# A change to a kernel

A Trainium2 kernel in Tile. Each change is traced through the code before it is run; then its result is given, and at the end why.

## The inputs

From the reference program:

~~~python
D_MODEL = 1024
BATCH = 1
SEQ = 1024
DEPTH = 2
CHUNK = 64
Q_BLOCK = 128
A_HEADS = 8
A_HEAD_DIM = 64
A_WIDTH = A_HEADS * A_HEAD_DIM
IDX_HEADS = 8
IDX_DIM = 64
TOPK_MAX = 256
B_WIDTH = 512
B_GROUPS = 8
SHORT_CONV = 3
C_WIDTH = 512
POOL_WINDOWS = (2, 4, 8, 16)
C_GROUPS = len(POOL_WINDOWS)
C_GROUP_DIM = C_WIDTH // C_GROUPS
D_HEADS = 8
D_NOPE = 64
D_ROPE = 32
D_V = 64
Q_LORA = 384
KV_LORA = 256
ROPE_BASE = 10000.0
D_FF = 2816
FFN_CONV = 3
LN_EPS = 1e-5
RMS_EPS = 1e-6
DN_ALPHA = (2 * DEPTH) ** 0.25
DN_BETA = (8 * DEPTH) ** -0.25
NEG = -1e30
EVEN_SIZES = (A_WIDTH, A_WIDTH, A_WIDTH, IDX_HEADS * IDX_DIM, IDX_DIM, IDX_HEADS,
              B_WIDTH, B_WIDTH, B_WIDTH)
EVEN_IN = sum(EVEN_SIZES)
EVEN_OUT = A_WIDTH + B_WIDTH
ODD_SIZES = (C_WIDTH, Q_LORA, KV_LORA, D_ROPE)
ODD_IN = sum(ODD_SIZES)
ODD_OUT = C_WIDTH + D_HEADS * D_V
N_EVEN = (DEPTH + 1) // 2
N_ODD = DEPTH // 2
kernel_name = "hybrid_streaming_dsa_shortconv_pool_mla"
~~~

The reference program's inputs, by name, type and shape:

~~~text
x: float32 [1, 1024, 1024]
c: float32 [1, 1024]
ada_w: float32 [2, 1024, 6144]
ada_b: float32 [2, 6144]
ln_mix_g: float32 [2, 1024]
ln_mix_b: float32 [2, 1024]
ln_ffn_g: float32 [2, 1024]
ln_ffn_b: float32 [2, 1024]
ev_w_in: float32 [1, 1024, 3656]
ev_conv_w: float32 [1, 3, 512]
ev_w_out: float32 [1, 1024, 1024]
od_w_in: float32 [1, 1024, 1184]
pool_w: float32 [1, 4, 128, 128]
pool_scale: float32 [1, 512]
q_norm_g: float32 [1, 384]
w_uq: float32 [1, 384, 768]
kv_norm_g: float32 [1, 256]
w_ukv: float32 [1, 256, 1024]
od_w_out: float32 [1, 1024, 1024]
ffn_w_up: float32 [2, 1024, 5632]
ffn_conv_w: float32 [2, 3, 5632]
ffn_w_down: float32 [2, 2816, 1024]
~~~

## The kernel

This version passes the check below. Parts that the changes do not touch are left out, as marked.

~~~python
import numpy as np
from contextlib import ExitStack
import concourse.bass as bass
import concourse.tile as tile
from concourse import mybir
from concourse._compat import with_exitstack
F32 = mybir.dt.float32
F32R = mybir.dt.float32r
I32 = mybir.dt.int32
BF16 = mybir.dt.bfloat16
AF = mybir.ActivationFunctionType
ALU = mybir.AluOpType
AX = mybir.AxisListType
PSUM = bass.MemoryType.PSUM
P = 128
D = 1024
S = 1024
KD = D // P
HALF = 512
DEPTH = 2
D_FF = 2816
NPAIR = D_FF // P
GRP = NPAIR // 2
ALPHA = (2 * DEPTH) ** 0.25
LN_EPS = 1e-5
RMS_EPS = 1e-6
TOPK = 256
BIG = 1e30
LOWEST = -3e38
NEGMASK = -float(2 ** 100)
NH = 8
AHEAD = 600
def _tiles(w, cols):
    w = np.asarray(w)
    k = w.shape[0] // P
    return np.ascontiguousarray(
        w[:, cols].reshape(k, P, -1).transpose(1, 0, 2).reshape(P, -1)
    )
def _chan(v):
    v = np.asarray(v)
    return np.ascontiguousarray(v.reshape(-1, P).T)
# ... lines 42 to 171 left out
def trunk(ctx, tc, t, out):
    nc = tc.nc
    V, A, G, T = nc.vector, nc.scalar, nc.gpsimd, nc.tensor
    def pool(name, bufs=1, side="left", space=None):
        if space is not None:
            return tc.tile_pool(name=name, bufs=bufs, space=space, reuse_waits="tile")
        return tc.tile_pool(name=name, bufs=bufs, side=side, reuse_waits="tile")
    cpool = ctx.enter_context(pool("const"))
    wpool = ctx.enter_context(pool("w", bufs=3))
    mm = ctx.enter_context(pool("mm", bufs=4, space=PSUM))
    dram = ctx.enter_context(tc.tile_pool(name="dram", bufs=1, space=bass.MemoryType.DRAM))
    ctx.enter_context(tc.manual_schedule(engines={mybir.EngineType.PE}))
    clock = [0.0]
    later = []
    def spend(us):
        clock[0] += us
    def defer(delay, fn):
        later.append((clock[0] + delay, len(later), fn))
        later.sort(key=lambda e: e[0])
    def tick():
        while later and later[0][0] <= clock[0]:
            later.pop(0)[2]()
    def drain():
        while later:
            later.pop(0)[2]()
    def load(dst, src, eng=None):
        (eng or nc.sync).dma_start(dst, src)
    def const(name, shape, dt=F32, src=None):
        c = cpool.tile(shape, dt, name=name)
        load(c, t[src or name])
        return c
    def bank(name):
        return mm.tile([P, HALF], F32, tag="mm", name=name)
    aux = [None]
    def bank2(name):
        return aux[0].tile([P, S], F32, tag="s", name=name)
    def bank_aux(name):
        return aux[0].tile([P, HALF], F32, tag="aux", name=name)
    def half(hf):
        return slice(hf * HALF, (hf + 1) * HALF)
    def split(hi, lo, src, lo_eng="dve"):
        A.copy(hi, src)
        (V if lo_eng == "dve" else G).tensor_tensor(lo, src, hi.bitcast(F32), ALU.subtract)
    def fetch(src, name):
        raw = wpool.tile([P, 1024], F32, tag="raw", name=f"raw_{name}", bufs=2)
        load(raw[:, : src.shape[-1]], src)
        return raw
    def divide(raw, n, name, lo_eng="dve"):
        hi = wpool.tile([P, 1024], F32R, tag="whi", name=f"whi_{name}")
        lo = wpool.tile([P, 1024], F32R, tag="wlo", name=f"wlo_{name}")
        split(hi[:, :n], lo[:, :n], raw[:, :n], lo_eng=lo_eng)
        return hi[:, :n], lo[:, :n]
    def weights(src, name, lo_eng="dve"):
        raw = fetch(src, name)
        with tc.high_priority(offset=AHEAD):
            return divide(raw, src.shape[-1], name, lo_eng)
    def mm3(ps, w, x, start, stop):
        (wh, wl), (xh, xl) = w, x
        T.matmul(ps, lhsT=wh, rhs=xh, start=start, stop=False)
        T.matmul(ps, lhsT=wh, rhs=xl, start=False, stop=False)
        T.matmul(ps, lhsT=wl, rhs=xh, start=False, stop=stop)
        spend(3 * max(ps.shape[-1], 60) / 2400.0)
    def project(ps, w, m, xs):
        n = len(xs)
        for k in range(n):
            o = slice(k * m, (k + 1) * m)
            mm3(ps, (w[0][:, o], w[1][:, o]), xs[k], k == 0, k == n - 1)
        tick()
    ident = const("ident", [P, P], src="c_id")
    ones_d = cpool.tile([P, P], F32, name="ones_d")
    V.memset(ones_d, 1.0 / D)
    ones = cpool.tile([P, 2], F32, name="ones")
    V.memset(ones, 1.0)
    ones_r = cpool.tile([P, 2], F32R, name="ones_r")
    V.tensor_copy(ones_r, ones)
    cT = const("cT", [P, KD])
    ada_b = const("ada_b", [P, 96])
    ln = const("ln", [P, 8 * DEPTH * 4])
    cond = cpool.tile([P, KD], F32, name="cond")
    A.activation(cond, cT, AF.Silu)
    eps_ln = cpool.tile([P, 1], F32, name="eps_ln")
    V.memset(eps_ln, LN_EPS)
    eps_rms = cpool.tile([P, 1], F32, name="eps_rms")
    V.memset(eps_rms, RMS_EPS)
    mod = [cpool.tile([P, 6, KD], F32, name=f"mod{l}") for l in range(DEPTH)]
    def columns(hi, lo, n):
        ps = bank("cs")
        for j in range(n):
            for x in (hi, lo):
                T.matmul(
                    ps[:, 2 * j : 2 * j + 2],
                    lhsT=x[:, j * P : (j + 1) * P],
                    rhs=ones_r,
                    start=x is hi,
                    stop=x is lo,
                )
        spend(0.06 * n)
        return ps[:, : 2 * n].rearrange("p (a b) -> p a b", b=2)[:, :, 0]
    def set_mod(l, part, c0, c1, ps):
        o = l * 48 + part * 8
        m_ = mod[l][:, part, c0:c1]
        V.tensor_tensor(m_, ps, ada_b[:, o + c0 : o + c1], ALU.add)
        if part % 3:
            V.tensor_scalar(m_, m_, 1.0, None, ALU.add)
    def modulation(tp, l, part, c, delay, bufs=1):
        acc = tp.tile([P, HALF], F32, tag="mod_acc", name="mod_acc", bufs=bufs)
        for k in range(KD):
            raw = tp.tile([P, HALF + 2], F32, tag="u", name="mod_raw", bufs=3 * bufs)[:, :HALF]
            load(raw, t["ada_w"][l, part, c, k])
            if k == 0:
                V.tensor_scalar(acc, raw, cond[:, 0:1], None, ALU.mult)
            else:
                V.scalar_tensor_tensor(acc, raw, cond[:, k : k + 1], acc, ALU.mult, ALU.add)
        hi = tp.tile([P, HALF], F32R, tag="mod_hi", name="mod_hi", bufs=bufs)
        lo = tp.tile([P, HALF], F32R, tag="mod_lo", name="mod_lo", bufs=bufs)
        split(hi, lo, acc)
        defer(delay, lambda: set_mod(l, part, 4 * c, 4 * c + 4, columns(hi, lo, 4)))
    def lnp(which, l):
        o = (which * DEPTH + l) * 8
        return ln[:, o : o + 8]
    def affine(name, l, mix, ml, mp):
        g, b = (lnp(0, l), lnp(1, l)) if mix else (lnp(2, l), lnp(3, l))
        f = cpool.tile([P, 4, KD], F32, name=name)
        V.tensor_scalar(f[:, 0], g, ALPHA, None, ALU.mult)
        V.tensor_scalar(f[:, 1], b, ALPHA, None, ALU.mult)
        V.tensor_tensor(f[:, 2], g, mod[ml][:, mp + 1], ALU.mult)
        V.tensor_tensor(f[:, 3], b, mod[ml][:, mp + 1], ALU.mult)
        V.tensor_tensor(f[:, 3], f[:, 3], mod[ml][:, mp], ALU.add)
        return f
    xa_dram = dram.tile([2, KD, P, HALF], F32, name="xa_dram")
    class Stream:
        def __init__(self, name, norm=True):
            self.s = ExitStack()
            hp = self.s.enter_context(pool(f"h_{name}", side="right"))
            self.t = [hp.tile([P, 2, KD, HALF], F32R, name=f"h_{name}_{i}") for i in range(2)]
            if norm:
                self.r = self.s.enter_context(pool(f"r_{name}", bufs=10, side="right"))
                self.tmp = self.s.enter_context(pool(f"ln_{name}", bufs=2, side="right"))
        def xs(self, hf):
            return [(self.t[hf][:, 0, k], self.t[hf][:, 1, k]) for k in range(KD)]
        def close(self):
            self.s.close()
    class Norm:
        def __init__(self, st, hf, gate, first=False):
            self.st, self.hf, self.gate, self.first = st, hf, gate, first
            self.r = [None] * KD
            self.acc = st.tmp.tile([P, HALF], F32, tag="acc", name="ln_acc")
        def residual(self, dt, ps):
            xa = self.st.tmp.tile([P, HALF], F32, tag="xa", name="xa")
            if self.first:
                load(xa, t["xT"][dt, :, half(self.hf)])
                G.tensor_scalar(xa, xa, ALPHA, 0.0, ALU.mult, ALU.add)
            else:
                load(xa, xa_dram[self.hf, dt])
            self.r[dt] = self.st.r.tile([P, HALF], F32, tag="r", name="r")
            self.gated(dt, ps, xa)
        def more(self, dt, ps):
            self.gated(dt, ps, self.r[dt])
        def gated(self, dt, ps, x):
            with tc.high_priority(offset=AHEAD):
                V.scalar_tensor_tensor(
                    self.r[dt], ps, self.gate[:, dt : dt + 1], x, ALU.mult, ALU.add
                )
        def add(self, dt):
            if dt == 1:
                G.tensor_tensor(self.acc, self.r[0], self.r[1], ALU.add)
            elif dt > 1:
                G.tensor_tensor(self.acc, self.acc, self.r[dt], ALU.add)
        def finish(self, f, h, dst=None, after=None):
            self.f, self.h, self.dst, self.after = f, h, dst, after
            defer(3.0, self.mean)
        def mean(self):
            r, tmp = self.r, self.st.tmp
            mean = bank_aux("ln_mean")
            T.matmul(mean, lhsT=ones_d, rhs=self.acc, start=True, stop=True)
            spend(0.85)
            acc = [tmp.tile([P, HALF], F32, tag=f"sq{e}", name="ln_sq", bufs=1) for e in range(2)]
            for dt in range(KD):
                V.tensor_tensor(r[dt], r[dt], mean, ALU.subtract)
                e = dt % 2
                if dt < 2:
                    A.activation(acc[e], r[dt], AF.Square)
                else:
                    sq = tmp.tile([P, HALF], F32, tag="sq", name="sq")
                    A.activation(sq, r[dt], AF.Square)
                    (G if e else V).tensor_tensor(acc[e], acc[e], sq, ALU.add)
            self.sq = acc
            defer(9.0, self.var)
        def var(self):
            r, tmp, f, hf = self.r, self.st.tmp, self.f, self.hf
            var = bank_aux("ln_var")
            for e in range(2):
                T.matmul(var, lhsT=ones_d, rhs=self.sq[e], start=e == 0, stop=e == 1)
            spend(1.7)
            rstd = tmp.tile([P, HALF], F32, tag="acc", name="rstd")
            A.activation(rstd, var, AF.Sqrt, bias=eps_ln)
            V.reciprocal(rstd, rstd)
            for dt in range(KD):
                V.tensor_tensor(r[dt], r[dt], rstd, ALU.mult)
                xo = tmp.tile([P, HALF], F32, tag="xo", name="xo")
                A.activation(
                    xo, r[dt], AF.Identity, bias=f[:, 1, dt : dt + 1], scale=f[:, 0, dt : dt + 1]
                )
                if self.h is None:
                    load(self.dst[dt, :, half(hf)], xo)
                    continue
                load(xa_dram[hf, dt], xo)
                h32 = tmp.tile([P, HALF], F32, tag="h32", name="h32")
                G.tensor_scalar(
                    h32, r[dt], f[:, 2, dt : dt + 1], f[:, 3, dt : dt + 1], ALU.mult, ALU.add
                )
                split(self.h.t[hf][:, 0, dt], self.h.t[hf][:, 1, dt], h32)
            if self.after is not None:
                self.after()
    class Early:
        def __init__(self, wsrc, k0, gate, first, ysplit, pool):
            self.pool = pool
            self.wsrc, self.k0, self.gate, self.first, self.ysplit = wsrc, k0, gate, first, ysplit
            self.steps = [(0, dt) for dt in range(KD)]
            self.loaded, self.ready = [], []
        def fetch(self):
            if not self.steps:
                return
            hf, dt = self.steps.pop(0)
            raw = self.pool.tile([P, 1024], F32, tag="raw", name=f"raw_{self.wsrc}_e", bufs=2)
            load(raw[:, :HALF], t[self.wsrc][dt][:, self.k0 * P : (self.k0 + 4) * P])
            load(raw[:, HALF:], t["xT"][dt, :, half(hf)] if self.first else xa_dram[hf, dt])
            self.loaded.append((hf, dt, raw))
        def prepare(self):
            if not self.loaded:
                return
            hf, dt, raw = self.loaded.pop(0)
            hi = wpool.tile([P, 1024], F32R, tag="whi", name=f"whi_{self.wsrc}_e")
            lo = wpool.tile([P, 1024], F32R, tag="wlo", name=f"wlo_{self.wsrc}_e")
            split(hi[:, :HALF], lo[:, :HALF], raw[:, :HALF])
            if self.first:
                G.tensor_scalar(raw[:, HALF:], raw[:, HALF:], ALPHA, 0.0, ALU.mult, ALU.add)
            self.ready.append((hf, dt, raw, hi, lo))
        def product(self):
            if self.ready:
                hf, dt, raw, hi, lo = self.ready[0]
                self.ps = bank("early")
                project(self.ps, (hi, lo), P, self.xs)
        def store(self):
            if self.ready:
                hf, dt, raw, hi, lo = self.ready.pop(0)
                xa, ps = raw[:, HALF:], self.ps
                V.scalar_tensor_tensor(xa, ps, self.gate[:, dt : dt + 1], xa, ALU.mult, ALU.add)
                load(xa_dram[hf, dt], xa)
# ... lines 421 to 436 left out
    def out_proj(st, wsrc, k0, ysplit, gate, f, first):
        for hf in range(2):
            ks = range(8) if hf else range(k0, k0 + 4)
            xs = ysplit(hf, ks)
            nm = Norm(st, hf, gate, first and hf)
            for dt in range(KD):
                src = t[wsrc][dt][:, ks[0] * P : (ks[-1] + 1) * P]
                w = weights(src, f"{wsrc}_{hf}_{dt}", lo_eng="pool" if hf else "dve")
                ps = bank("oproj")
                project(ps, w, P, xs)
# ... lines 447 to 449 left out
    def ffn(l, st, gate, f, dst, between=None):
        with ExitStack() as s:
            tmp = s.enter_context(pool(f"ffn_tmp{l}", bufs=2))
            gp = s.enter_context(pool(f"ffn_g{l}"))
            taps = gp.tile([P, 2 * NPAIR, 3], F32, name=f"taps{l}")
            load(taps, t["ffn_conv"][l])
            halo = gp.tile([P, 2 * NPAIR, 2], F32, name=f"halo{l}")
            V.memset(halo, 0.0)
            for hf in range(2):
                xs = st.xs(hf)
                nm = None
                for grp in range(2):
                    g = gp.tile([P, 2, GRP, HALF], F32R, tag="g", name=f"g_{l}_{hf}_{grp}")
                    for j in range(GRP):
                        pr = grp * GRP + j
                        uc = []
                        for c in (pr, NPAIR + pr):
# ... lines 467 to 469 left out
                            u = tmp.tile([P, HALF + 2], F32, tag="u", name="u", bufs=3)
# ... lines 471 to 474 left out
                            y = tmp.tile([P, HALF], F32, tag=f"cv{len(uc)}", name="cv")
# ... lines 476 to 483 left out
                        V.tensor_tensor(val, val, gt, ALU.mult)
                        split(g[:, 0, j], g[:, 1, j], val)
                        if between is not None:
                            between(tmp, hf, grp, j)
# ... lines 488 to 490 left out
                    for dt in range(KD):
# ... lines 492 to 495 left out
                        for k in range(GRP):
                            w, o = (wa, k) if k < 6 else (wb, k - 6)
                            o = slice(o * P, (o + 1) * P)
                            mm3(ps, (w[0][:, o], w[1][:, o]), gx[k], k == 0, k == GRP - 1)
                        if grp == 0:
                            nm.residual(dt, ps)
                        else:
                            nm.more(dt, ps)
                            nm.add(dt)
                        tick()
                nm.finish(f(), None if dst is not None else st, dst)
    class Unit:
        def __init__(self, tmp, psum, i, scores_fn, peak_fn, weigh_fn, v_fn, out_fn):
            self.tmp, self.psum, self.i, self.w = tmp, psum, i, (i + 1) * P
            self.scores_fn, self.peak_fn, self.weigh_fn = scores_fn, peak_fn, weigh_fn
            self.v_fn, self.out_fn = v_fn, out_fn
        def scores(self):
            n = S if self.i >= 4 else HALF
            self.ps = self.psum.tile([P, n], F32, tag=f"s{n}", name="s", bufs=1)
            self.scores_fn(self.ps)
        def peak(self):
            tmp = self.tmp
            if self.i >= 4:
                self.pr = tmp.tile([P, S], F32, tag="prb", name="prb", bufs=2)
            else:
                self.pr = tmp.tile([P, HALF], F32, tag="prs", name="prs", bufs=2)
            self.mx = tmp.tile([P, 1], F32, tag="mx", name="mx", bufs=4)
            self.peak_fn(self.ps[:, : self.w], self.pr[:, : self.w], self.mx)
        def weigh(self):
            self.ss = self.tmp.tile([P, 1], F32, tag="ss", name="ss", bufs=4)
            self.weigh_fn(self.ps[:, : self.w], self.pr[:, : self.w], self.mx, self.ss)
        def invert(self):
            self.rs = self.tmp.tile([P, 1], F32, tag="rs", name="rs", bufs=4)
            V.reciprocal(self.rs, self.ss)
        def normalise(self):
            pr = self.pr[:, : self.w]
            G.tensor_scalar(pr, pr, self.rs, 0.0, ALU.mult, ALU.add)
        def transpose(self):
            self.pt = []
            for c in range(0, self.i + 1, 4):
                m = min(4, self.i + 1 - c)
                pt = bank("pt")
                for j in range(m):
                    T.transpose(
                        pt[:, j * P : (j + 1) * P], self.pr[:, (c + j) * P : (c + j + 1) * P], ident
                    )
                spend(0.11 * m)
                self.pt.append(pt[:, : m * P])
        def evacuate(self):
            for c, pt in enumerate(self.pt):
                n = pt.shape[-1]
                ph = self.tmp.tile([P, HALF], F32R, tag="ph", name="ph", bufs=3)
                pl = self.tmp.tile([P, HALF], F32R, tag="pl", name="pl", bufs=3)
                split(ph[:, :n], pl[:, :n], pt)
                self.pt[c] = (ph, pl)
        def values(self):
            self.yps = self.psum.tile([P, P], F32, tag="y", name="yps", bufs=1)
            vh, vl = self.v_fn()
            for j in range(self.i + 1):
                ph, pl = self.pt[j // 4]
                o = slice((j % 4) * P, (j % 4) * P + P)
                mm3(
                    self.yps[:64], (vh[:, j], vl[:, j]), (ph[:, o], pl[:, o]),
                    j == 0, j == self.i,
                )
        def put(self):
            self.out_fn(self.yps[:64])
    def pipeline(units, tasks):
        n = len(units)
        E = mybir.EngineType
# ... lines 566 to 569 left out
                def run(lag, stage):
                    if 0 <= k - lag < n:
                        getattr(units[k - lag], stage)()
# ... lines 573 to 585 left out
    def scores(ps, i, qhl, khl, rows):
        qc = slice(i * P, (i + 1) * P)
        w = (i + 1) * P
        for c in range(0, w, HALF):
            e = min(c + HALF, w)
            mm3(
                ps[:, c:e],
                (qhl[0][rows, qc], qhl[1][rows, qc]),
                (khl[0][rows, c:e], khl[1][rows, c:e]),
                True,
                True,
            )
    def stack(dst, src, c, scale=None):
        for n in range(2):
            own, rest = slice(64 * n, 64 * n + 64), slice(64 - 64 * n, 128 - 64 * n)
            A.copy(dst[n][own, c], src[own])
            V.tensor_tensor(dst[n][rest, c], src[own], dst[n][own, c].bitcast(F32), ALU.subtract)
    def scores2(ps, i, q, kh, kl, rows):
        qc = slice(i * P, (i + 1) * P)
        w = (i + 1) * P
        for c in range(0, w, HALF):
            e = min(c + HALF, w)
            T.matmul(ps[:, c:e], lhsT=q[:, qc], rhs=kh[:, c:e], start=True, stop=False)
            T.matmul(ps[:, c:e], lhsT=q[rows, qc], rhs=kl[rows, c:e], start=False, stop=True)
            spend(2 * max(e - c, 256) / 2400.0)
    auxs = ExitStack()
    aux[0] = auxs.enter_context(pool("sp", bufs=2, space=PSUM))
    ev = ExitStack()
    evp = ev.enter_context(pool("ev", side="right"))
    dd = [None, None] + [evp.tile([P, (i + 1) * P], F32, name=f"dd{i}") for i in range(2, 8)]
    dtab = evp.tile([P, S], F32, name="dtab")
    qs = evp.tile([P, 4], F32, name="qs")
    evs = ExitStack()
    evsp = evs.enter_context(pool("evs", side="right"))
    lim = evsp.tile([P, 12], F32, name="lim")
    bits = evsp.tile([P, 31, 6], I32, name="bits")
    ctap = evsp.tile([P, 4, 3], F32, name="ctap")
    h = Stream("m0", norm=False)
    ipx = ExitStack()
    ip = ipx.enter_context(pool("idx", side="right"))
    tmp = ipx.enter_context(pool("idxtmp", bufs=2, side="right"))
    start = ExitStack()
    tmp0 = start.enter_context(pool("start", bufs=3))
    kih = ip.tile([P, S], F32R, name="kih")
    kil = ip.tile([P, S], F32R, name="kil")
    wiT = ip.tile([P, S], F32, name="wiT")
    wi = ip.tile([P, 8, 8], F32, name="wi")
    qi = ip.tile([P, 8, S], F32R, name="qi")
    def start_load(k):
        raw = tmp0.tile([P, KD, 2 * P], F32, tag="ada0", name="ada0")
        load(raw, t["ada_0"][k])
        x = tmp.tile([P, S], F32, tag="rl", name="x")
        load(x, t["xT"][k], A)
        acc = tmp0.tile([P, 2 * P], F32, tag="acc0", name="acc0", bufs=2)
        V.tensor_scalar(acc, raw[:, 0], cond[:, 0:1], None, ALU.mult)
        for j in range(1, KD):
            V.scalar_tensor_tensor(acc, raw[:, j], cond[:, j : j + 1], acc, ALU.mult, ALU.add)
        hi = tmp0.tile([P, 2 * P], F32R, tag="hi0", name="hi0", bufs=2)
        lo = tmp0.tile([P, 2 * P], F32R, tag="lo0", name="lo0", bufs=2)
        split(hi, lo, acc)
        return x, hi, lo
    def start_mod(k, x, hi, lo):
        ps = columns(hi, lo, 2)
        for part in range(2):
            set_mod(0, part, k, k + 1, ps[:, part : part + 1])
        A.activation(x, x, AF.Identity, bias=mod[0][:, 0, k : k + 1], scale=mod[0][:, 1, k : k + 1])
        for hf in range(2):
            split(h.t[hf][:, 0, k], h.t[hf][:, 1, k], x[:, half(hf)])
    w_first = [None] * 3
    first = [
        (0, 72, bank2("kiwi")),
        (1, P, bank2("qi0")),
        (2, P, [bank("qi1a"), bank("qi1b")]),
    ]
    def start_products(k):
        for n, m, ps in first:
            for hf in range(2):
                d = ps[hf] if isinstance(ps, list) else ps[:m, half(hf)]
                o = slice(k * m, (k + 1) * m)
                w = w_first[n]
                mm3(
                    d, (w[0][:, o], w[1][:, o]), (h.t[hf][:, 0, k], h.t[hf][:, 1, k]),
                    k == 0, k == KD - 1,
                )
    pend = []
    for k in range(KD):
        pend.append(start_load(k))
        if k == 1:
            w_first[0] = weights(t["w_kiwi"], "kiwi", lo_eng="pool")
            w_first[1] = weights(t["w_ev"][0], "qi0", lo_eng="pool")
        if k == 3:
            w_first[2] = weights(t["w_ev"][1], "qi1", lo_eng="pool")
        if k >= 1:
            start_mod(k - 1, *pend[k - 1])
        if k >= 4:
            start_products(k - 4)
    start_mod(KD - 1, *pend[KD - 1])
    for k in range(4, 8):
        start_products(k)
    load(dtab, t["c_dist"])
    load(qs, t["c_qs"])
    load(lim, t["c_lim"])
    load(bits, t["c_bits"].rearrange("p (a b) -> p a b", b=6))
    load(ctap, t["ev_conv"])
    for hf in range(2):
        c = half(hf)
        ps = first[0][2][:, c]
        for o in (0, 64):
            A.copy(kih[o : o + 64, c], ps[0:64])
            V.tensor_tensor(
                kil[o : o + 64, c], ps[0:64], kih[o : o + 64, c].bitcast(F32), ALU.subtract
            )
        A.mul(wiT[64:72, c], ps[64:72], 8 ** -0.5 * 64 ** -0.5)
        stack((qi[:, 0], qi[:, 1]), first[1][2][:, c], c)
        stack((qi[:, 2], qi[:, 3]), first[2][2][hf], c)
    start.close()
    modx = ExitStack()
    modp = modx.enter_context(pool("modp"))
    for m in (2, 3):
        w = weights(t["w_ev"][m], f"qi{m}", lo_eng="pool")
        for hf in range(2):
            c = half(hf)
            ps = bank("qi")
            project(ps, w, P, h.xs(hf))
            stack((qi[:, 2 * m], qi[:, 2 * m + 1]), ps, c)
            modulation(modp, 0, m, hf, 10.0, bufs=2)
    ps = bank("wit")
    for i in range(8):
        T.transpose(ps[:, 8 * i : 8 * i + 8], wiT[64:72, i * P : (i + 1) * P], ident[64:72, 64:72])
    V.tensor_copy(wi, ps[:, 0:64].rearrange("p (a b) -> p a b", b=8))
    for i in range(7, 1, -1):
        w_ = (i + 1) * P
        if i > 3:
            modulation(modp, 0, 4 + i % 2, (7 - i) // 2, 10.0, bufs=2)
        for hd in range(8):
            rows = slice(64 * (hd % 2), 64 * (hd % 2) + 64)
            ps = bank2("idx_s")
            scores2(ps, i, qi[:, hd], kih, kil, rows)
            tick()
            rl = tmp.tile([P, S], F32, tag="rl", name="rl")
            A.activation(rl[:, :w_], ps[:, :w_], AF.Relu)
            wc = wi[:, i, hd : hd + 1]
            if hd == 0:
                V.tensor_scalar(dd[i], rl[:, :w_], wc, None, ALU.mult)
            else:
                V.scalar_tensor_tensor(dd[i], rl[:, :w_], wc, dd[i], ALU.mult, ALU.add)
    drain()
    modx.close()
    ipx.close()
    prj = ExitStack()
    tmp = prj.enter_context(pool("prj", bufs=1, side="right"))
    sel = ExitStack()
    tk = sel.enter_context(pool("tk", side="right"))
    eq = tk.tile([P, S], F32, name="eq")
    pre = tk.tile([P, S], F32, name="pre")
    junk = [x.bitcast(BF16)[:, o : o + S] for x in (eq, pre) for o in (0, S)]
    turn = [0]
    def count(cnt, d, w, thr, op):
        turn[0] += 1
        V.tensor_scalar(junk[turn[0] % 4][:, :w], d, thr, 0.0, op, ALU.add, accum_out=cnt)
    class Rows:
        def __init__(self, b0):
            def small(n, dt=F32):
                return tk.tile([P, 3], dt, name=f"{n}{b0}")
            self.cnt = [tk.tile([P, 1], F32, name=f"cnt{b0}_{j}") for j in range(3)]
            self.pos, self.sig, self.kk = small("pos"), small("sig"), small("kk")
            self.tau, self.cand, self.ok = small("tau", I32), small("cand", I32), small("ok", I32)
            self.all, self.xt, self.need = small("all"), small("xt"), small("need")
            self.b0 = b0
            self.blk = [(j, dd[b0 + j + 2], (b0 + j + 3) * P) for j in range(3)]
        def exclude(self, j):
            _, d, w = self.blk[j]
            V.memset(d[0:64, w - 64 : w], LOWEST)
        def gather(self):
            for j in range(3):
                V.tensor_copy(self.all[:, j : j + 1], self.cnt[j])
        def setup(self):
            b0 = self.b0
            for j, d, w in self.blk:
                self.exclude(j)
                count(self.cnt[j], d, w, 0.0, ALU.is_ge)
            self.gather()
            V.tensor_scalar(self.pos, self.all, float(TOPK), None, ALU.is_ge)
            V.tensor_scalar(self.sig, self.pos, 2.0, -1.0, ALU.mult, ALU.add)
            V.tensor_tensor(self.kk, self.pos, lim[:, 6 + b0 : 9 + b0], ALU.mult)
            V.tensor_tensor(self.kk, self.kk, lim[:, b0 : b0 + 3], ALU.add)
            for j, d, w in self.blk:
                V.tensor_scalar(d, d, self.sig[:, j : j + 1], None, ALU.mult)
                self.exclude(j)
            V.memset(self.tau, 0)
        def propose(self, bit):
            b = bits[:, bit, self.b0 : self.b0 + 3]
            return [lambda: V.tensor_tensor(self.cand, self.tau, b, ALU.bitwise_or)]
        def counts(self):
            c = self.cand.bitcast(F32)
            return [
                lambda j=j, d=d, w=w: count(self.cnt[j], d, w, c[:, j : j + 1], ALU.is_ge)
                for j, d, w in self.blk
            ]
        def decide(self):
            return [
                lambda j=j: V.tensor_tensor(
                    self.ok[:, j : j + 1], self.cnt[j], self.kk[:, j : j + 1], ALU.is_ge
                )
                for j in range(3)
            ] + [lambda: V.copy_predicated(self.tau, self.ok, self.cand)]
        def result(self):
            V.tensor_tensor(self.xt, self.tau.bitcast(F32), self.sig, ALU.mult)
            for j, d, w in self.blk:
                V.tensor_scalar(d, d, self.sig[:, j : j + 1], None, ALU.mult)
                self.exclude(j)
                count(self.cnt[j], d, w, self.xt[:, j : j + 1], ALU.is_gt)
            self.gather()
            V.tensor_scalar(self.need, self.all, -1.0, float(TOPK), ALU.mult, ALU.add)
        def mask(self):
            for j, d, w in self.blk:
                x1 = self.xt[:, j : j + 1]
                V.tensor_scalar(eq[:, :w], d, x1, None, ALU.is_equal)
                V.tensor_tensor_scan(pre[:, :w], eq[:, :w], eq[:, :w], 0.0, ALU.add, ALU.bypass)
                V.scalar_tensor_tensor(
                    eq[:, :w], pre[:, :w], self.need[:, j : j + 1], eq[:, :w], ALU.is_le, ALU.mult
                )
                V.scalar_tensor_tensor(d, d, x1, eq[:, :w], ALU.is_gt, ALU.add)
                V.tensor_scalar(d, d, BIG, -BIG, ALU.mult, ALU.add)
                V.tensor_tensor(d, d, dtab[:, S - w :], ALU.add)
    with tc.manual_schedule(engines={mybir.EngineType.DVE}):
        rows_ = [Rows(0), Rows(3)]
        for r in rows_:
            r.setup()
        other = []
        for step in range(31):
            for r in rows_:
                todo = r.counts()
                if step == 0:
# ... lines 820 to 826 left out
                while other:
                    other.pop(0)()
                other = r.decide() + (r.propose(29 - step) if step < 30 else [])
        for fn in other:
            fn()
# ... lines 832 to 838 left out
    q32 = evq.tile([P, 4, S], F32, name="q32")
    yb = evq.tile([P, 4, S], F32, name="yb")
    evkv = ExitStack()
    evk = evkv.enter_context(pool("evk"))
    k32 = evk.tile([P, 4, S], F32, name="k32")
    v32 = evk.tile([P, 8, 4 * P], F32, name="v32")
    with prj:
        for m in range(8):
            w = weights(t["w_ev"][20 + m], f"qk{m}", lo_eng="pool")
            for hf in range(2):
                ps = bank("qk")
                project(ps, w, P, h.xs(hf))
                if m < 4:
                    A.activation(q32[:, m, half(hf)], ps, AF.Copy, scale=qs[:, m : m + 1])
                else:
                    A.copy(k32[:, m - 4, half(hf)], ps)
        def to_rows(vt, m, hf):
            ps = bank("vT")
            for j in range(4):
                T.transpose(ps[:, j * P : (j + 1) * P], vt[:, j * P : (j + 1) * P], ident)
            spend(0.45)
            A.copy(
                v32[:, hf * 4 : hf * 4 + 4, m * P : (m + 1) * P],
                ps.rearrange("p (a b) -> p a b", b=P),
            )
        for m in range(4):
            w = weights(t["w_ev"][4 + m], f"v{m}", lo_eng="pool")
            for hf in range(2):
                ps = bank("v")
                project(ps, w, P, h.xs(hf))
                vt = tmp.tile([P, HALF], F32, tag="vt", name="vt")
                A.copy(vt, ps)
                defer(2.0, lambda vt=vt, m=m, hf=hf: to_rows(vt, m, hf))
        for m in range(4):
            wc = weights(t["w_ev"][12 + m], f"cg{m}", lo_eng="pool")
            wx = weights(t["w_ev"][16 + m], f"xb{m}", lo_eng="pool")
            wb = weights(t["w_ev"][8 + m], f"bg{m}", lo_eng="pool")
            prev = None
            for hf in range(2):
                ps = bank("cg")
                project(ps, wc, P, h.xs(hf))
                cg = tmp.tile([P, HALF], F32, tag="cg", name="cg")
# ... lines 881 to 883 left out
                xb = tmp.tile([P, HALF], F32, tag="xb", name="xb")
                A.copy(xb, ps)
                u = tmp.tile([P, HALF + 2], F32, tag="cx", name="cx", bufs=2)
                if hf == 0:
                    G.memset(u[:, 0:2], 0.0)
                else:
                    A.copy(u[:, 0:2], prev[:, HALF:])
                G.tensor_tensor(u[:, 2:], cg, xb, ALU.mult)
# ... lines 892 to 906 left out
    with ExitStack() as s:
# ... lines 908 to 911 left out
        def prepare(m):
            shapes = (("q", [P, S]), ("k", [P, S]), ("v", [P, 8, P]))
            for nm, shape in shapes:
                pairs[m, nm] = tuple(
                    pp.tile(shape, F32R, tag=nm + e, name=nm + e) for e in "hl"
                )
            for hf in range(2):
                c, r = half(hf), slice(4 * hf, 4 * hf + 4)
                for nm, o in (("q", c), ("k", c), ("v", r)):
                    src = {"q": q32[:, m, c], "k": k32[:, m, c]}.get(nm)
                    if src is None:
                        src = v32[:, r, m * P : (m + 1) * P]
                    hi, lo = pairs[m, nm]
                    split(hi[:, o], lo[:, o], src)
                    if m:
                        yield
        def unit(m, i, n):
# ... lines 929 to 931 left out
            def peak(ps, pr, mx):
                V.tensor_tensor_reduce(
                    out=pr, in0=ps, in1=dd[i] if i >= 2 else dtab[:, S - w :],
                    scale=-slope, scalar=-LOWEST, op0=ALU.add, op1=ALU.min, accum_out=mx,
                )
            def weigh(ps, pr, mx, ss):
                A.activation(pr, pr, AF.Exp, bias=mx, scale=-1.0, accum_out=ss)
# ... lines 939 to 951 left out
        ysp = s.enter_context(pool("ybs")).tile([P, 2, 4, HALF], F32R, name="ybs")
        def ysplit(hf, xs):
            for k in range(4):
                split(ysp[:, 0, k], ysp[:, 1, k], yb[:, k, half(hf)], lo_eng="pool")
                xs.append((ysp[:, 0, k], ysp[:, 1, k]))
                yield
# ... lines 958 to 968 left out
    with ExitStack() as s:
        yp = s.enter_context(pool("ysp"))
        def ysplit(hf, ks):
            xs = []
            for k in ks:
                y = yp.tile([P, 2, HALF], F32R, tag="y", name=f"y_{hf}", bufs=8)
                split(y[:, 0], y[:, 1], (ya if k < 4 else yb)[:, k % 4, half(hf)])
                xs.append((y[:, 0], y[:, 1]))
            return xs
        out_proj(h, "w_evo", 0, ysplit, mod[0][:, 2], fm[0], True)
    evy.close()
    def between(tp, hf, grp, j):
        if j % 3 == 1 and (grp or j > 6):
            n = hf * 6 + grp * 2 + j // 3 - (0 if grp else 2)
            modulation(tp, 1, n // 2, n % 2, 22.0)
    def after_mix():
        if ff[0] is None:
            ff[0] = affine("ff0", 0, False, 1, 0)
        return ff[0]
# ... lines 988 to 990 left out
    rope = odp.tile([P, S], F32, name="rope")
    load(rope, t["c_rope"])
    icnt = odp.tile([P, 4, 16], F32, name="icnt")
    load(icnt, t["c_cnt"].rearrange("p (a b) -> p a b", b=16))
    pws = odp.tile([P, 4], F32, name="pws")
    load(pws, t["pool_s"])
    latg = odp.tile([P, 5], F32, name="latg")
    load(latg, t["lat_g"])
    mask = odp.tile([1, 192], F32R, name="mask")
    ones_lat = odp.tile([P, 2, P], F32, name="ones_lat")
    V.memset(ones_lat[:, 0], 1.0 / 384)
    V.memset(ones_lat[:, 1], 1.0 / 256)
    lat = odp.tile([P, 2, 5, S], F32R, name="lat")
    yc = dram.tile([2, 4, P, HALF], F32, name="yc_dram")
    yd = dram.tile([2, 4, P, HALF], F32, name="yd_dram")
    kr = dram.tile([2, 32, S], F32R, name="kr_dram")
    def rotate(dst, ps, a0, rtab0, c, tmp, tag1, tag2):
        t1 = tmp.tile([P, HALF], F32, tag=tag1, name="rot1", bufs=2)
        t2 = tmp.tile([P, HALF], F32, tag=tag2, name="rot2", bufs=1)
        V.tensor_tensor(t1[64:96], ps[a0 : a0 + 32], rope[rtab0 : rtab0 + 32, c], ALU.mult)
        V.tensor_tensor(
            t2[64:96], ps[a0 + 32 : a0 + 64], rope[rtab0 + 32 : rtab0 + 64, c], ALU.mult
        )
        V.tensor_tensor(dst, t1[64:96], t2[64:96], ALU.add)
    with ExitStack() as s:
        tmp = s.enter_context(pool("odprj", bufs=1))
        mraw = tmp.tile([1, 192], F32, tag="pu", name="mraw")
        load(mraw, t["c_mask"])
        V.tensor_copy(mask, mraw)
        edge = tmp.tile([P, 4, 16], F32, name="edge")
        V.memset(edge, 0.0)
        def latents(hf, z, acc, n, mi, lo):
            ps = bank("ms")
            T.matmul(ps, lhsT=ones_lat[:, mi], rhs=acc, start=True, stop=True)
            spend(0.85)
            rstd = tmp.tile([P, HALF], F32, tag="zrstd", name="zrstd")
            A.activation(rstd, ps, AF.Sqrt, bias=eps_rms)
            V.reciprocal(rstd, rstd)
            for m in range(n):
                V.scalar_tensor_tensor(
                    z[m], z[m], latg[:, lo + m : lo + m + 1], rstd, ALU.mult, ALU.mult
                )
                split(lat[:, 0, lo + m, half(hf)], lat[:, 1, lo + m, half(hf)], z[m])
        def mix(hf, m, ph, pl):
            w = weights(t["pool_w"][m], f"pool{hf}_{m}")
            ps = bank("pool")
            project(ps, w, P, [(ph, pl)])
            yt = tmp.tile([P, HALF], F32, tag="zsq", name="yt")
            A.mul(yt, ps, pws[:, m : m + 1])
            load(yc[hf, m], yt)
        for hf in range(2):
            c = half(hf)
            xs = h.xs(hf)
            for base, n, mi, lo in ((4, 3, 0, 0), (7, 2, 1, 3)):
                z = []
                acc = tmp.tile([P, HALF], F32, tag="zacc", name="zacc", bufs=2)
                for m in range(n):
                    w = weights(t["w_od"][base + m], f"lat{hf}_{base + m}", lo_eng="pool")
                    ps = bank("lat")
                    project(ps, w, P, xs)
                    z.append(h.r.tile([P, HALF], F32, tag="r", name="z"))
                    with tc.high_priority(offset=AHEAD):
                        A.copy(z[m], ps)
                        if m == 0:
                            A.activation(acc, ps, AF.Square)
                        else:
                            sq = tmp.tile([P, HALF], F32, tag="zsq", name="zsq")
                            A.activation(sq, ps, AF.Square)
                            V.tensor_tensor(acc, acc, sq, ALU.add)
                defer(
                    9.0 if mi == 0 else 6.0, lambda hf=hf, z=z, acc=acc, n=n, mi=mi, lo=lo: latents(hf, z, acc, n, mi, lo)
                )
            w = weights(t["w_kr"], f"kr{hf}", lo_eng="pool")
            ps = bank("kr")
            project(ps[:64], w, 64, xs)
            kr32 = tmp.tile([P, HALF], F32, tag="zacc", name="kr32", bufs=2)
            rotate(kr32[64:96], ps, 0, 0, c, tmp, "zacc", "zsq")
            krh = tmp.tile([P, HALF], F32R, tag="pdh", name="krh")
            krl = tmp.tile([P, HALF], F32R, tag="pdl", name="krl")
            split(krh[64:96], krl[64:96], kr32[64:96])
            load(kr[0, :, c], krh[64:96], G)
            load(kr[1, :, c], krl[64:96], G)
            for m in range(4):
                w = weights(t["w_od"][m], f"u{hf}_{m}", lo_eng="pool")
                ps = bank("u")
                project(ps, w, P, xs)
                u = tmp.tile([P, 16 + HALF], F32, tag="pu", name="pu")
# ... lines 1078 to 1082 left out
                for e in range(m + 1):
                    sh = 1 << e
                    a = 16 - (2 << m) + (2 << e)
                    n_ = tmp.tile([P, 16 + HALF], F32, tag=f"pw{e % 2}", name="pw")
                    V.tensor_tensor(n_[:, a:], s_[:, a:], s_[:, a - sh : 16 + HALF - sh], ALU.add)
                    s_ = n_
                pd = tmp.tile([P, HALF], F32, tag="zacc", name="pd", bufs=2)
                win = 2 << m
                if hf == 0:
                    V.tensor_tensor(s_[:, 16:32], s_[:, 16:32], icnt[:, m], ALU.mult)
                    V.tensor_tensor(pd[:, 0:16], s_[:, 16:32], u[:, 16:32], ALU.subtract)
                    o = 16
                else:
                    o = 0
                V.scalar_tensor_tensor(
                    pd[:, o:], s_[:, 16 + o :], 1.0 / win, u[:, 16 + o :], ALU.mult, ALU.subtract
                )
                ph = h.r.tile([P, HALF], F32R, tag="r", name="pdh")
                pl = h.r.tile([P, HALF], F32R, tag="r", name="pdl")
                split(ph, pl, pd)
                defer(9.0, lambda hf=hf, m=m, ph=ph, pl=pl: mix(hf, m, ph, pl))
        drain()
    h.close()
    auxs.close()
    with ExitStack() as s:
# ... lines 1108 to 1112 left out
        v32 = vp.tile([P, 8, HALF], F32, name="mv32")
        kk_, qq_, vv_ = {}, {}, {}
        def prepare_k(m):
            kh = [pp.tile([P, S], F32R, tag="kh", name="kh", bufs=3) for _ in range(2)]
            kl = [pp.tile([P, S], F32R, tag="kl", name="kl", bufs=3) for _ in range(2)]
            for e in range(2):
                kk_[2 * m + e] = (kh[e], kl[e])
            raw = fetch(t["w_uk"][m], f"uk{m}")
            yield
            yield
            w = divide(raw, t["w_uk"].shape[-1], f"uk{m}")
            yield
            for e in range(2):
                load(kh[e][64:96], kr[0], G)
                load(kl[e][64:96], kr[1], G)
            for hf in range(2):
# ... lines 1129 to 1132 left out
                for e in range(2):
                    split(kh[e][0:64, c], kl[e][0:64, c], ps[64 * e : 64 * e + 64])
        def prepare_q(hd):
            raw = fetch(t["w_uq"][hd], f"uq{hd}")
            qh = pp.tile([P, S], F32R, tag="qh", name="qh")
            ql = pp.tile([P, S], F32R, tag="ql", name="ql")
            qq_[hd] = (qh, ql)
            yield
            yield
            w = divide(raw, t["w_uq"].shape[-1], f"uq{hd}")
            yield
            qts = []
            for hf in range(2):
# ... lines 1146 to 1149 left out
                qt = tmp.tile([P, HALF], F32, tag="q32", name="qt")
# ... lines 1151 to 1154 left out
            for c, qt in qts:
                split(qh[0:96, c], ql[0:96, c], qt[0:96], lo_eng="pool")
        def prepare_v(hd):
            vh = pp.tile([P, 8, 64], F32R, tag="vh", name="vh")
            vl = pp.tile([P, 8, 64], F32R, tag="vl", name="vl")
            vv_[hd] = (vh, vl)
            split(vh, vl, v32[:, :, 64 * hd : 64 * hd + 64], lo_eng="pool")
            yield
        def at_once(g):
            for _ in g:
                pass
        def unit(hd, i):
            w_ = (i + 1) * P
            m, n = hd // 2, hd % 2
            def sc(ps):
                scores(ps, i, qq_[hd], kk_[hd], slice(0, 96))
                T.matmul(
                    ps[:, w_ - 64 : w_], lhsT=mask[:, 0:128], rhs=mask[:, 128:192],
                    start=False, stop=True, skip_group_check=True,
                )
            def peak(ps, pr, mx):
                V.tensor_reduce(mx, ps, AX.X, ALU.max, negate=True)
            def weigh(ps, pr, mx, ss):
                A.activation(pr, ps, AF.Exp, bias=mx, accum_out=ss)
            def put(ps):
                y = tmp.tile([64, P], F32, tag="yo", name="yo")
                A.copy(y, ps)
                c = (i % 4) * P
                load(yd[i // 4, m, 64 * n : 64 * n + 64, c : c + P], y)
# ... lines 1184 to 1198 left out
        for hd in range(NH):
            if hd:
                if hd % 2 == 0:
                    tasks.append((8 * hd - 8, prepare_k(hd // 2)))
                tasks.append((8 * hd - 9 if hd > 1 else 0, prepare_q(hd)))
                tasks.append((8 * hd - 3, prepare_v(hd)))
            units += [unit(hd, j) for i in range(4) for j in (i, i + 4)]
        ycp = s.enter_context(pool("ycs"))
        ysp = ycp.tile([P, 2, 4, HALF], F32R, name="ycs")
        def ysplit(hf, xs):
            for k in range(4):
                src = ycp.tile([P, HALF], F32, tag="ycl", name="ycl")
                load(src, yc[hf, k])
                yield
                yield
                split(ysp[:, 0, k], ysp[:, 1, k], src, lo_eng="pool")
                xs.append((ysp[:, 0, k], ysp[:, 1, k]))
        early = Early("w_odo", 0, mod[1][:, 2], False, ysplit, ycp)
# ... lines 1217 to 1222 left out
    with ExitStack() as s:
        yp = s.enter_context(pool("ysp2"))
        def ysplit2(hf, ks):
            xs = []
            for k in ks:
                src = yp.tile([P, HALF], F32, tag="ydl", name="ydl", bufs=6)
                load(src, yc[hf, k] if k < 4 else yd[hf, k - 4])
                y = yp.tile([P, 2, HALF], F32R, tag="y", name=f"yo_{hf}", bufs=12)
                split(y[:, 0], y[:, 1], src)
                xs.append((y[:, 0], y[:, 1]))
            return xs
        out_proj(h, "w_odo", 4, ysplit2, mod[1][:, 2], fm[1], False)
    last = cpool.tile([P, 2, KD], F32, name="last")
# ... lines 1236 to 1241 left out
def build(nc, arrays):
    t = {
        k: nc.dram_tensor(f"in_{k}", v.shape, mybir.dt.from_np(v.dtype), kind="ExternalInput").ap()
        for k, v in arrays.items()
    }
    out = nc.dram_tensor("out_xT", (KD, P, S), F32, kind="ExternalOutput").ap()
    with tile.TileContext(nc) as tc:
        trunk(tc, t, out)
def kernel(**inputs):
    import concourse.bacc as bacc
    from concourse.bass_utils import run_bass_kernel_spmd
    arrays = layout(inputs)
    nc = bacc.Bacc("TRN2", target_bir_lowering=False, num_devices=1)
    build(nc, arrays)
    r = run_bass_kernel_spmd(nc, [{f"in_{k}": v for k, v in arrays.items()}], core_ids=[0])
    y = r.results[0]["out_xT"].reshape(D, S)
    return np.ascontiguousarray(y.T)[None]
~~~

## The check

Each version is built for the chip and then run in the instruction-level simulator with its race detector on. The run must end, and the outputs must be finite and agree with the reference within bounds. A version can fail by a data race, a semaphore race, a deadlock, NaN or inf, wrong values, a read of memory that it has not written, or a refusal by the build. The simulator fills memory that was never written with NaN and refuses most reads of bytes that still belong to an earlier tile. Tile gives a tile its slot at its first write; tiles of one tag take their slots in the order in which the code first writes them, while other ready work may be reordered; a deadlock over slots is found when the kernel is built.

## Change 1, to the kernel above

~~~diff
--- before.py
+++ after.py
@@ -273,18 +273,25 @@
         V.tensor_tensor(m_, ps, ada_b[:, o + c0 : o + c1], ALU.add)
         if part % 3:
             V.tensor_scalar(m_, m_, 1.0, None, ALU.add)
-    def modulation(tp, l, part, c, delay, bufs=1):
-        acc = tp.tile([P, HALF], F32, tag="mod_acc", name="mod_acc", bufs=bufs)
+    def modulation(tp, l, part, c, delay, bufs=1, eng="dve"):
+        acc = tp.tile([P, HALF], F32, tag=f"mod_acc_{eng}", name="mod_acc", bufs=1 if eng == "pool" else bufs)
         for k in range(KD):
-            raw = tp.tile([P, HALF + 2], F32, tag="u", name="mod_raw", bufs=3 * bufs)[:, :HALF]
+            tag = "u" if eng == "dve" else "u_pool"
+            raw = tp.tile([P, HALF + 2], F32, tag=tag, name="mod_raw", bufs=4 if bufs == 2 else 3)[:, :HALF]
             load(raw, t["ada_w"][l, part, c, k])
-            if k == 0:
-                V.tensor_scalar(acc, raw, cond[:, 0:1], None, ALU.mult)
+            ck = cond[:, k : k + 1]
+            if eng == "pool":
+                x = raw if k else acc
+                G.tensor_scalar(x, raw, ck, 0.0, ALU.mult, ALU.add)
+                if k:
+                    G.tensor_tensor(acc, acc, x, ALU.add)
+            elif k == 0:
+                V.tensor_scalar(acc, raw, ck, None, ALU.mult)
             else:
-                V.scalar_tensor_tensor(acc, raw, cond[:, k : k + 1], acc, ALU.mult, ALU.add)
-        hi = tp.tile([P, HALF], F32R, tag="mod_hi", name="mod_hi", bufs=bufs)
-        lo = tp.tile([P, HALF], F32R, tag="mod_lo", name="mod_lo", bufs=bufs)
-        split(hi, lo, acc)
+                V.scalar_tensor_tensor(acc, raw, ck, acc, ALU.mult, ALU.add)
+        hi = tp.tile([P, HALF], F32R, tag=f"mod_hi_{eng}", name="mod_hi", bufs=1)
+        lo = tp.tile([P, HALF], F32R, tag=f"mod_lo_{eng}", name="mod_lo", bufs=1)
+        split(hi, lo, acc, lo_eng=eng)
         defer(delay, lambda: set_mod(l, part, 4 * c, 4 * c + 4, columns(hi, lo, 4)))
     def lnp(which, l):
         o = (which * DEPTH + l) * 8
@@ -708,7 +715,7 @@
             ps = bank("qi")
             project(ps, w, P, h.xs(hf))
             stack((qi[:, 2 * m], qi[:, 2 * m + 1]), ps, c)
-            modulation(modp, 0, m, hf, 10.0, bufs=2)
+            modulation(modp, 0, m, hf, (8.0, 14.0)[hf], bufs=2, eng=("dve", "pool")[hf])
     ps = bank("wit")
     for i in range(8):
         T.transpose(ps[:, 8 * i : 8 * i + 8], wiT[64:72, i * P : (i + 1) * P], ident[64:72, 64:72])
@@ -716,7 +723,10 @@
     for i in range(7, 1, -1):
         w_ = (i + 1) * P
         if i > 3:
-            modulation(modp, 0, 4 + i % 2, (7 - i) // 2, 10.0, bufs=2)
+            e = i % 2
+            modulation(
+                modp, 0, 4 + (7 - i) // 2, e, (8.0, 14.0)[e], bufs=2, eng=("dve", "pool")[e]
+            )
         for hd in range(8):
             rows = slice(64 * (hd % 2), 64 * (hd % 2) + 64)
             ps = bank2("idx_s")
~~~

### Trace

1. The diff, hunk by hunk.
   - `modulation` gains `eng`. The tags become `mod_acc_{eng}`, `mod_hi_{eng}` and `mod_lo_{eng}`, with acc at one slot for pool and hi/lo at one slot each. Raw loads use tag `u` or `u_pool` with 4 or 3 slots. A GpSimd branch does multiply then add. `split` gets `lo_eng=eng`.
   - The `for m in (2, 3)` calls use delay 8.0 on dve for half 0 and 14.0 on pool for half 1.
   - The `i > 3` calls get new part and c formulas, with engine and delay chosen by `i % 2`.

2. Arithmetic of the pool branch. At k = 0, `x = raw if k else acc` gives acc, and `G.tensor_scalar(x, raw, ck, 0.0, ...)` writes acc = raw0*cond0, so acc is written before it is read. At k = 1, x is raw: raw1 is scaled in place, then `G.tensor_tensor(acc, acc, x, ALU.add)` runs. At k = 7 the last product is added, giving eight terms. The dve branch has the old expressions with `ck` substituted. The values agree up to rounding.

3. Legality. `acc`, `raw`, `cond`, `hi` and `lo` all lie in SBUF. The Trainium skill's PSUM page says GpSimd cannot touch PSUM; here it does not. `G.tensor_scalar` with a [P,1] scalar and immediate 0.0 has the form of `normalise`. `split(..., lo_eng="pool")` picks G and writes an F32R `lo`, as in `weights`. Nothing is refused here.

4. Do consecutive GpSimd instructions race? The Trainium skill's GPSIMD page warns that the cores are not ordered against each other when one reads partitions another core wrote. Each operand here covers partitions 0 to 127 at the same partition index, so each core reads its own 16; Tile also tracks the dependence acc to acc and raw to raw.

5. Coverage of `mod[0]`. First loop: (2,0), (2,1), (3,0), (3,1). Second: i = 7 gives part 4, c 1; i = 6 gives part 4, c 0; i = 5 gives part 5, c 1; i = 4 gives part 5, c 0. All of parts 2 to 5, both column groups, are written once. `drain()` runs before `modx.close()`, so every deferred `columns` call is traced while its pool is open.

6. Tag consistency. In `modp` every call has `bufs=2`, so `u` and `u_pool` have 4 slots throughout. From `between`, bufs is 1 and eng is dve, so `u` has 3 slots, equal to the printed `u` tile of `ffn` with `bufs=3`, and its shape is the same. acc, hi and lo there have one slot as before.

7. One slot for hi and lo: is a tile overwritten before its deferred matmuls read it? One projection spends 8 * 3 * 512/2400 = 5.12 us. Let T be the clock at m = 2, half 0.
   - dve 1 is due T+8 and is popped by the tick at T+10.24, before dve 2 is made.
   - pool 1 is made at T+5.12 and due T+19.12. pool 2 is made at T+15.36, and pool 3 (i = 7) at the same clock, since the wit transposes spend nothing.
   - So pool 2 and pool 3 are traced before pool 1's `columns`. The release of a tile depends on all its accessors, including those traced later, so pool 2's `A.copy(hi, ...)` waits for pool 1's matmuls. No overwrite occurs.

8. Can that wait form a cycle? PE is scheduled in program order. After pool 2 and 3 are traced, PE has the wit transposes, then the i = 7 heads at 0.853 us each, then the dve 2 and pool 1 columns at about T+18.24 and T+19.12. Those heads need bank2 slots, freed by the ACT `Relu` and the DVE `scalar_tensor_tensor` into `dd[7]`; neither reads a modulation tile. Ready Relu work may go ahead of the ACT copy that lacks its slot.
   - Was this situation present before? With delay 10 and two slots, the fifth hi (i = 7) was traced at T+15.36 while the third and fourth were still due at T+20.24 and T+25.36. The fifth needed the third's slot, with the same Relu work in between, so the builder orders that shape of wait.
   - On GpSimd, pool 2's `lo` waits on PE, but the m = 3 weights' pool splits precede it and no index score needs GpSimd.

9. Order of the same-engine columns. pool 2 and pool 3 are both due T+29.36 and run back to back on PE: pool 2's matmuls, then pool 3's, whose hi takes the slot pool 2's matmuls have just freed. pool 4 (i = 5) and dve 3, 4 are due later than their predecessors on the same tag. PE order therefore matches slot order on each tag; PE may stall, but each stall waits only on earlier PE work.

10. The tied due time: `later.sort` on tuples with the same first two fields is not given here, since `key=lambda e: e[0]` compares only the time and the sort is stable. pool 2 stays ahead of pool 3.

11. acc and raw rotation. pool's acc has one slot: pool 2's k = 0 write waits for the copy and subtract of pool 1's split. With four `u_pool` slots, load 4 waits for the k = 0 read of the first tile, load 5 for the k = 1 add. These depend on GpSimd only, and finish without PE until the split, as in step 8.

12. Space, with 32-byte padding per tile.
   - modp before: 6 tiles of 2048 = 12288, plus 6 * 2080 = 12480, total 24768. After: 7 * 2048 = 14336, plus 8 * 2080 = 16640, total 30976.
   - Right side: ev 16896 + 4096 + 32 = 21024; evs about 896; h 65536; idx 3 * 4096 + 256 + 32768 = 45312; idxtmp 8192. Sum 140960.
   - Left: w 8192 + 24576 = 32768; const about 2816 from printed tiles, some later ones estimated.
   - Total about 207520 against about 208 KiB, so about 5300 remain.
   - Cross-check: the `start` pool held 3 * 8192 + 6 * 1024 = 30720 beside the same right side, so the passing kernel already held a total within 256 bytes of this one.

13. `modx.close()` and reuse: later left-side pools take modp's bytes; the GpSimd readers of `u_pool` and the PE readers of hi/lo are recorded accessors, so later writers are ordered after them.

14. Weighing. No certain fault was found. The riskiest access is the write of pool 2's hi/lo into the single slot that pool 1's later-traced `columns` still reads; the release depending on every accessor, and PE's order in step 9, close it. Next is space, closed by the sum in step 12. The forecast is that the version passes.

Verdict before the run: it passes the check (chance of passing: 88 in 100).

### Result

The version passed the check.

## Why change 1 passed

A near version deadlocked:

~~~text
DeadlockException: Deadlock detected!
Tile whi_qk3_2232 (needed by I-2234, InstTensorCopy from kernel.py::213) is waiting for a slot of tag 'whi' of pool 'w' (bufs=3); all of that tag's slots are held by whi_qk0_2058, whi_qk1_2116, whi_qk2_2174.
Tile raw_qk5_2346 (needed by I-2347, InstDMACopy from kernel.py::198) is waiting for a slot of tag 'raw' of pool 'w' (bufs=2); all of that tag's slots are held by raw_qk3_2230, raw_qk4_2288.
Tile mod_hi_985 (needed by I-987, InstTensorCopy from kernel.py::213) is waiting for a slot of tag 'mod_hi' (without tag= or offset=, a tile's tag is its name) of pool 'modp' (bufs=2); all of that tag's slots are held by mod_hi_836, mod_hi_882.
[cut]
~~~

From that version to this one:

~~~diff
--- before.py
+++ after.py
@@ -290,6 +290,6 @@
             else:
                 V.scalar_tensor_tensor(acc, raw, ck, acc, ALU.mult, ALU.add)
-        hi = tp.tile([P, HALF], F32R, tag="mod_hi", name="mod_hi", bufs=bufs)
-        lo = tp.tile([P, HALF], F32R, tag="mod_lo", name="mod_lo", bufs=bufs)
+        hi = tp.tile([P, HALF], F32R, tag=f"mod_hi_{eng}", name="mod_hi", bufs=1)
+        lo = tp.tile([P, HALF], F32R, tag=f"mod_lo_{eng}", name="mod_lo", bufs=1)
         split(hi, lo, acc, lo_eng=eng)
         defer(delay, lambda: set_mod(l, part, 4 * c, 4 * c + 4, columns(hi, lo, 4)))
@@ -716,5 +716,5 @@
             project(ps, w, P, h.xs(hf))
             stack((qi[:, 2 * m], qi[:, 2 * m + 1]), ps, c)
-            modulation(modp, 0, m, hf, (10.0, 20.0)[hf], bufs=2, eng=("dve", "pool")[hf])
+            modulation(modp, 0, m, hf, (8.0, 14.0)[hf], bufs=2, eng=("dve", "pool")[hf])
     ps = bank("wit")
     for i in range(8):
@@ -726,5 +726,5 @@
             e = i % 2
             modulation(
-                modp, 0, 4 + (7 - i) // 2, e, (10.0, 20.0)[e], bufs=2, eng=("dve", "pool")[e]
+                modp, 0, 4 + (7 - i) // 2, e, (8.0, 14.0)[e], bufs=2, eng=("dve", "pool")[e]
             )
         for hd in range(8):
~~~

The place most likely to break is the wait of a new `hi`/`lo` for its slot. A slot is freed only by the deferred `columns` matmuls, and PE runs these in due-time order. The rule, from the code and the message, is that a tile's `columns` must not come on PE before those of earlier tiles that hold every slot of its tag; with one slot, the `columns` must run in the order in which the tiles are first written.

The near version shared `mod_hi` (two slots) between delays 10.0 and 20.0. With T the clock at the first `modulation`, and 0.24 spent per `columns(hi, lo, 4)`, the m = 3 pool tile and the i = 7 pool tile are both made at T+15.60 and due T+35.60. The i = 6 dve tile is made near T+22.67 and due T+32.67. PE therefore places its matmuls first, while the two pool tiles hold both slots. These are likely `mod_hi_985` against `mod_hi_836` and `mod_hi_882`; the message does not name the calls. The `whi` and `raw` waits likely queue behind the stalled PE.

`tag=f"mod_hi_{eng}"` with the matching `mod_lo` line gives each engine its own queue. Within one engine the delay is constant, so due times follow creation order, and the stable sort keeps the pool tie at T+29.60 in order. No run of the 8.0 and 14.0 delays alone, on shared tags, is shown.

On a chip. No chip run of this version is shown, and a pass in the simulator leaves that open.

The trace in hindsight. The forecast was right. Step 9 decided it: "PE order therefore matches slot order on each tag".

Step 7 is false in "pool 2 is made at T+15.36": dve 1's `columns` spends 0.24 first, so T+15.60. Step 8's "T+18.24" is T+18.48, and its old-version "T+15.36", "T+20.24" and "T+25.36" are T+15.84, T+20.48 and T+25.84. Step 9's "T+29.36" is T+29.60.

Step 11's "depend on GpSimd only" is false: pool 3's first `acc` write waits for pool 2's split, whose ACT copy waits for pool 1's matmuls.

Step 8 also has `bank2` slots freed by the DVE `scalar_tensor_tensor`; only the `Relu` reads them, and the DVE instruction frees the `rl` slot that a later `Relu` needs.

The orders survive these corrections. Step 8's "the builder orders that shape of wait" was inferred from the older version. Step 12 estimated left-out const tiles. The pass settles the slot and space doubts.

To carry over. When deferred consumers with different delays release tiles of one tag, compute the due times with every `spend` included, and check that the in-order engine does not reach a tile's consumer before those of earlier tiles that hold every slot of the tag; with one slot, it must reach them in the order in which the tiles are first written.
